# A change to a kernel

A Trainium2 kernel in raw Bass. Each change is traced through the code before it is run; then its result is given, and at the end why.

## The inputs

From the reference program:

~~~python
D_MODEL = 1024
BATCH = 1
SEQ = 1024
DEPTH = 1
DEC_BATCH = 8
DEC_SEQ = 8
PAST_LEN = 8192
PAGE_SIZE = 128
RW_HEAD = 64
RW_HEADS = D_MODEL // 128
RW_DIM = RW_HEADS * RW_HEAD
RW_DECAY_LORA = 64
RW_A_LORA = 64
RW_GATE_LORA = 128
RW_LN_EPS = 64e-5
RW_COLS = 3 * RW_DIM + RW_DECAY_LORA + RW_A_LORA + RW_GATE_LORA
SSM_DIM = D_MODEL
SSM_HEAD = 64
SSM_HEADS = SSM_DIM // SSM_HEAD
SSM_GROUPS = 2
SSM_STATE = 128
SSM_CONV = 4
SSM_CHUNK = 128
SSM_CONV_DIM = SSM_DIM + 2 * SSM_GROUPS * SSM_STATE
SSM_COLS = SSM_DIM + SSM_CONV_DIM + SSM_HEADS
GATE_COLS = 2 * D_MODEL
IN_COLS = RW_COLS + SSM_COLS + GATE_COLS
PEER_HEADS = 8
PEER_NKEYS = 128
PEER_EXPERTS = PEER_NKEYS * PEER_NKEYS
PEER_TOPK = 16
PEER_DKEY = 256
PEER_BLOCK = 128
NORM_EPS = 1e-6
kernel_name = 'rwkv7_mamba2_peer_hybrid_step'
~~~

The reference program's inputs, by name, type and shape:

~~~text
x_prompt: float32 [1, 1024, 1024]
x_sample: float32 [8, 8, 1024]
c_prompt: float32 [1, 1024]
c_sample: float32 [8, 1024]
state_shift: float32 [1, 8, 1024]
state_wkv: float32 [1, 8, 8, 64, 64]
state_conv: float32 [1, 8, 3, 1536]
state_ssm: float32 [1, 8, 16, 64, 128]
w_ada: float32 [1, 1024, 6144]
b_ada: float32 [1, 6144]
norm1_g: float32 [1, 1024]
w_in: float32 [1, 1024, 6416]
rw_mu: float32 [1, 1792]
rw_w0: float32 [1, 512]
rw_w2: float32 [1, 64, 512]
rw_a0: float32 [1, 512]
rw_a2: float32 [1, 64, 512]
rw_g2: float32 [1, 128, 512]
rw_k_k: float32 [1, 512]
rw_k_a: float32 [1, 512]
rw_r_k: float32 [1, 8, 64]
rw_ln_w: float32 [1, 512]
rw_ln_b: float32 [1, 512]
ssm_conv_w: float32 [1, 4, 1536]
ssm_conv_b: float32 [1, 1536]
ssm_dt_bias: float32 [1, 16]
ssm_A_log: float32 [1, 16]
ssm_D: float32 [1, 16]
ssm_norm_w: float32 [1, 1024]
w_pa: float32 [1, 512, 1024]
w_pb: float32 [1, 1024, 1024]
w_out: float32 [1, 1024, 1024]
norm2_g: float32 [1, 1024]
peer_wq: float32 [1, 1024, 2048]
peer_keys: float32 [1, 8, 2, 128, 128]
peer_u: float32 [1, 16384, 1024]
peer_v: float32 [1, 16384, 1024]
final_g: float32 [1024]
w_ada_f: float32 [1024, 2048]
b_ada_f: float32 [2048]
~~~

## The kernel

This version passes the check below. Parts that the changes do not touch are left out, as marked.

~~~python
from contextlib import ExitStack
import numpy as np
import concourse.bass as bass
from concourse import mybir
F32 = mybir.dt.float32
F32R = mybir.dt.float32r
I32 = mybir.dt.int32
U32 = mybir.dt.uint32
ALU = mybir.AluOpType
ACT = mybir.ActivationFunctionType
AX = mybir.AxisListType
P = 128
# ... lines 13 to 19 left out
NCOND = 1 + NSEQ
# ... lines 21 to 23 left out
SH, SD, SG, SN = 16, 64, 2, 128
# ... lines 25 to 31 left out
CL = 64
# ... lines 33 to 59 left out
        self.sem, self.steps, self.n, self.lead = sem, list(steps), len(steps), lead
# ... lines 61 to 86 left out
        self.nc, self.ctx, self.io, self.sems, self.old = nc, ctx, io, [], []
    def sem(self, name):
        self.sems.append(self.nc.alloc_semaphore(name=name))
        return self.sems[-1]
# ... lines 91 to 104 left out
def scale_gain(k, at, g):
    return k.nc.vector.scalar_tensor_tensor(out=k.mod[:, at:at + 8, :], in0=k.mod[:, at:at + 8, :], scalar=1.0,
                                            in1=bc(k.par[:, PCOLS[g]].unsqueeze(2), [P, 8, NCOND]),
                                            op0=ALU.add, op1=ALU.mult)
def phase_start(k, pj, low_at):
    nc, io = k.nc, k.io
    NSMP = NSEQ * DSEQ
    xh, xl = pj.xh, pj.xl
    with ExitStack() as ctx:
        sb = lambda n, s, dt=F32: ctx.enter_context(nc.sbuf_tensor(n, s, dt))
        cT = k.cT
        ce = sb("ce", [P, KC, NCOND])
        w = [sb(f"ada_w{i}", [P, KC, 512]) for i in range(2)]
        row = [sb(f"ada_row{i}", [NCOND, 512]) for i in range(2)]
# ... lines 119 to 153 left out
        with nc.Block() as block:
# ... lines 155 to 174 left out
            def _(act):
                act.wait_ge(s_c, 16)
                nc.scalar.activation(ce[:, :, :], cT[:, :, :], ACT.Exp, scale=-1.0).then_inc(s_exp, 1)
                def row_copy(g):
# ... lines 179 to 181 left out
                    nc.scalar.activation(row[g % 2][:, :], ps[g % 2][0:NCOND, :], ACT.Copy).then_inc(s_row, 1)
# ... lines 183 to 202 left out
                nc.scalar.activation(k.shift_out[:, :, 1:NCOND], xe[:, :, 1 + SEQ + DSEQ:TX:DSEQ + 1], ACT.Copy).then_inc(s_last, 1)
# ... lines 204 to 229 left out
            def _(pe):
                def group(g):
# ... lines 232 to 234 left out
                    for kc in range(KC):
                        mm = nc.tensor.matmul(ps[g % 2][0:NCOND, :], cT[:, kc, :], w[g % 2][:, kc, :],
                                              start=kc == 0, stop=kc == KC - 1)
                    mm.then_inc(s_mm, 1)
                def turn(g):
# ... lines 240 to 242 left out
                    for m in range(4):
                        mm = nc.tensor.matmul(pst[g % 2][:, m * NCOND:(m + 1) * NCOND], row[g % 2][:, m * P:(m + 1) * P],
                                              k.ident[0:NCOND, 0:NCOND], start=True, stop=True)
# ... lines 246 to 261 left out
            def _(dve):
# ... lines 263 to 282 left out
                for g in range(G):
                    dve.wait_ge(s_turn, g + 1)
                    v.tensor_tensor(k.mod[:, 4 * g:4 * g + 4, :], pst[g % 2][:, 0:4 * NCOND].rearrange("p (m c) -> p m c", m=4),
                                    bc(k.par[:, 4 * g:4 * g + 4].unsqueeze(2), [P, 4, NCOND]), ALU.add).then_inc(s_mod, 1)
# ... lines 287 to 289 left out
                def modulate(kc):
# ... lines 291 to 294 left out
                    v.tensor_tensor(smp_in(kc), smp_in(kc), bc(a[:, 1:NCOND].unsqueeze(2), [P, NSEQ, DSEQ]),
                                    ALU.mult).then_inc(*MO.inc("samples_scaled"))
                    dve.wait_ge(MO.sem, MO.done("samples_scaled", kc))
                    v.tensor_tensor(smp(kc)[:, :, 1:1 + DSEQ], smp_in(kc), bc(b[:, 1:NCOND].unsqueeze(2), [P, NSEQ, DSEQ]),
# ... lines 299 to 415 left out
        io = self.k.io
# ... lines 417 to 441 left out
def phase_inputs(k, pj):
    nc, io = k.nc, k.io
    with ExitStack() as ctx:
# ... lines 445 to 452 left out
        new = c_.take(P, NXBC, NCOND, PADP)
# ... lines 454 to 472 left out
        s_out = [k.sem(f"cv_out{i}_stored") for i in range(2)]
# ... lines 474 to 497 left out
        with nc.Block() as block:
# ... lines 499 to 594 left out
            def _(act):
# ... lines 596 to 606 left out
                for i in range(2):
                    act.sem_inc(s_out[i], 32)
# ... lines 609 to 612 left out
                with act.Fori(0, NXBC // 2) as r:
                    for h in range(2):
# ... lines 615 to 622 left out
                        ac.activation(new[:, bass.ds(m, 1), 1:NCOND, :].rearrange("p a s t -> p (a s) t"), smp[:, :, DSEQ:],
                                      ACT.Copy).then_inc(*CA.inc("new"))
                        act.wait_ge(CD.sem, CD.now("tap3", m))
                        act.wait_ge(s_out[h], 32 * r + 32)
                        ac.activation(sg[h][:, 0:CONV_OUT], acc[h][:, 0:CONV_OUT], ACT.Sigmoid).then_inc(*CA.inc("sigmoid"))
                        act.wait_ge(CD.sem, CD.now("silu", m))
                        act.dma_start(io["xbc"][m][:, 0:SEQ], sg[h][:, 0:SEQ]).then_inc(s_out[h], 16)
                        act.dma_start(io["xbc"][m][:, SEQ:T].rearrange("p (s t) -> p s t", s=NSEQ),
                                      conv_sample_view(sg[h])[:, :, 0:DSEQ]).then_inc(s_out[h], 16)
# ... lines 632 to 636 left out
                for h in range(2):
                    act.wait_ge(s_out[h], 32 * (NXBC // 2) + 32)
# ... lines 639 to 950 left out
        after = lambda *steps: [f"{s}_0" for s in steps]
# ... lines 952 to 959 left out
class RwSampleInput:
    def __init__(self, k, ctx):
        right = lambda n, s: ctx.enter_context(k.nc.sbuf_tensor(f"rws_{n}", s, F32, side="right"))
        self.k, self.in5, self.S = k, right("in", [P, 5, NPAIR, CL]), right("state", [P, NSEQ, NPAIR, CL])
        self.s_in = k.sem("rws_loaded")
    def load(self, eng):
        io = self.k.io
        eng.dma_start(self.in5[:, :, :, :], io["rwc"][NCH]).then_inc(self.s_in, 16)
        eng.dma_start(self.S[:, :, :, :], io["wkvT"].rearrange("s p a v -> p s a v")).then_inc(self.s_in, 16)
# ... lines 969 to 976 left out
        self.s_in = [k.sem(f"sp_rows{i}_loaded") for i in range(2)]
    def load_x(self, eng, c):
        tok = slice(c * SL, (c + 1) * SL)
        eng.dma_start(self.inx[c % 3][:, :, :], self.k.io["xbc"][:, :, tok].rearrange("a p t -> p a t")).then_inc(self.s_x[c % 3], 16)
    def load_rows(self, eng, c):
        tok, h = slice(c * SL, (c + 1) * SL), c % 2
        rows = self.k.io["ssd_rows"]
        eng.dma_start(self.rows[h][:, :, :], rows[:, :, tok]).then_inc(self.s_in[h], 16)
        one_row = rows[:, 1:2, tok].rearrange("h o t -> o h t")
        eng.dma_start(self.csb[h][:, :, :], bc(one_row, [P, SH, SL])).then_inc(self.s_in[h], 16)
    def load_d(self, eng):
        for q, part in enumerate(halves()):
            eng.dma_start(self.d[part, :], bc(self.k.io["ssm_D"][q:q + 1, :], [64, KC])).then_inc(self.k.s_d, 16)
def phase_rw_prompt(k, rws, ssd):
    nc, io = k.nc, k.io
    BANK_Y, BANK_S, BANK_MOD = 0, 1, 2
    with ExitStack() as ctx:
        b = RwBuffers(k, ctx, "rwc", LEVELS, (0, 1), [], [], [], sets=2)
        PE, AC, DV = b.PE, b.AC, b.DV
        each = lambda steps: [f"{s}_{h}" for h in range(2) for s in steps]
        PS = Progress(k.sem("rwc_pe_state"), *each(["rhs", "u", "row", "y", "s", "turn"]))
        AS = Progress(k.sem("rwc_act_state"), *each(["u", "row", "y"]))
        DS = Progress(k.sem("rwc_dve_state"), *[f"{s}_{h}" for h in range(2) for s in ("rhs", "s_add", "s", "mod")])
        sb = lambda n, s: ctx.enter_context(nc.sbuf_tensor(f"rwc_{n}", s, F32))
        in5 = [k.first_chunk] + [sb(f"in{i}", [P, 5, NPAIR, CL]) for i in range(1, 4)]
        S = sb("state", [P, NPAIR, CL])
        y = [sb(f"y{i}", [P, NPAIR, CL]) for i in range(2)]
        ada_at = nc.sbuf_base
        wa, wal = zip(*[(sb(f"ada{i}", [P, KC, ADA_STEP * P]), k.twin(f"rwc_ada_low{i}", [P, KC, ADA_STEP * P])) for i in range(2)])
        wah = [ctx.enter_context(nc.sbuf_tensor(f"rwc_ada_high{i}", [P, KC, ADA_STEP * P], F32R)) for i in range(2)]
        cond = ctx.enter_context(nc.sbuf_tensor("rwc_cond", [P, KC, 2 * NCOND], F32R))
        fold = sb("fold", [2 * NCOND, NCOND])
        s_in = [k.s_first_chunk] + [k.sem(f"rwc_in{i}_loaded") for i in range(1, 4)]
        s_wa = [k.sem(f"rwc_ada{i}_loaded") for i in range(2)]
        s_mod = k.sem("rwc_gains_scaled")
        s_y = [k.sem(f"rwc_y{i}_stored") for i in range(2)]
        s_wkv = k.sem("rwc_state_stored")
        s_rows_copied = k.sem("rwc_v_rows_copied")
        s_init = k.sem("rwc_state_zeroed")
        s_cond = k.sem("rwc_cond_split")
        s_ah = k.sem("rwc_ada_high_made")
        s_al = k.sem("rwc_ada_low_made")
        heads = [(p_, rows) for p_ in range(NPAIR) for rows in halves()]
        four = lambda bank: b.ps[:, bank, 0:256].rearrange("p (a t) -> p a t", a=4)
        ACOLS = ADA_STEP * P
        row = sb("ada_row", [2 * NCOND, ACOLS])
        rowp = b.ps[0:2 * NCOND, BANK_MOD, 0:ACOLS]
        modp = b.ps[:, BANK_MOD, ACOLS:ACOLS + ADA_STEP * NCOND].rearrange("p (m c) -> p m c", m=ADA_STEP)
        R = NCH // 2
        levels = DSEQ.bit_length() - 1
        bs = RwSampleBuffers(k, ctx, b, b.sets[R % 2][0], levels)
# ... lines 1028 to 1034 stand in the diff
        def since(eng, S_, step, r):
            if r >= 0:
                eng.wait_ge(S_.sem, S_.done(step, r))
        with nc.Block() as block:
            @block.sync
            def _(sp):
                def load_in(c):
                    sp.dma_start(in5[c % 4][:, :, :, :], io["rwc"][c]).then_inc(s_in[c % 4], 16)
                def load_ada(c):
                    sp.dma_start(wa[c % 2][:, :, :], io["w_ada_rest"][c]).then_inc(s_wa[c % 2], 16)
                load_in(1)
                for c in range(2):
                    load_ada(c)
                for c in range(2, 4):
                    load_in(c)
                for c in range(NCH):
                    r, h = c // 2, c % 2
                    for i in range(COPY_CHUNK):
                        copy_rows(k, sp, COPY_CHUNK * c + (k.copied + i), s_rows_copied)
                    if c == NCH - 6:
                        rws.load(sp)
                    if c == NCH - 4:
                        for i in range(2):
                            ssd.load_x(sp, i)
                        ssd.load_rows(sp, 1)
                        ssd.load_d(sp)
                    if c == NCH - 2:
                        sp.wait_ge(PS.sem, PS.done("y_0", R - 2))
                        ssd.load_rows(sp, 0)
                    if c + 2 < NCH:
                        sp.wait_ge(PS.sem, PS.done(f"row_{h}", r))
                        load_ada(c + 2)
                    if c + 4 < NCH:
                        sp.wait_ge(PS.sem, PS.done(f"y_{h}", r))
                        load_in(c + 4)
                    sp.wait_ge(AS.sem, AS.done(f"y_{h}", r))
                    sp.dma_start(io["rw_y"][c], y[h][:, :, :]).then_inc(s_y[h], 16)
                sp.wait_ge(DS.sem, DS.done("s_1", R - 1))
                sp.dma_start(io["wkv_out"][0], S[:, :, :]).then_inc(s_wkv, 16)
                sp.wait_ge(bs.AC.sem, bs.AC.done("y_0"))
                sp.dma_start(io["rw_y"][NCH], bs.y[:, :, :]).then_inc(s_out, 16)
                sp.wait_ge(bs.DV.sem, bs.DV.done("s_0"))
                sp.dma_start(io["wkv_out"][1:NCOND].rearrange("s p a v -> p s a v"), rws.S[:, :, :, :]).then_inc(s_out, 16)
# ... lines 1078 to 1084 stand in the diff
                g = nc.gpsimd
                g.tensor_copy(cond[:, :, 0:NCOND], k.cT[:, :, :]).then_inc(s_cond, 1)
                g.tensor_tensor(fold[:, :], k.ident[0:2 * NCOND, 0:NCOND], k.ident[0:2 * NCOND, NCOND:2 * NCOND], ALU.add).then_inc(s_cond, 1)
                pool.wait_ge(s_cond, 2)
                g.tensor_tensor(cond[:, :, NCOND:2 * NCOND], k.cT[:, :, :], cond[:, :, 0:NCOND].bitcast(F32), ALU.subtract).then_inc(s_cond, 1)
                for c in range(NCH):
                    pool.wait_ge(s_wa[c % 2], 16 * (c // 2) + 16)
                    for kc in range(KC):
                        g.tensor_copy(wah[c % 2][:, kc, :], wa[c % 2][:, kc, :]).then_inc(s_ah, 1)
                    for kc in range(KC):
                        pool.wait_ge(s_ah, KC * c + kc + 1)
                        g.tensor_tensor(wal[c % 2][:, kc, :], wa[c % 2][:, kc, :], wah[c % 2][:, kc, :].bitcast(F32),
                                        ALU.subtract).then_inc(s_al, 1)
                    if c == 1:
                        k.clear_retired()
            @block.tensor
            def _(pe):
                def state_part(r):
                    at = at_of(pe, r)
                    for h, ch in enumerate(b.sets[r % 2]):
                        x = in5[(2 * r + h) % 4]
                        rest = (nc.tensor.matmul(rowp, cond[:, kc, :], part[:, kc, :], start=kc == 0 and part is wah[h],
                                                 stop=kc == KC - 1 and part is wal[h])
                                for kc in range(KC) for part in (wah[h], wal[h]))
                        if h:
                            at(DS, "s_0")
                        elif r:
                            since(pe, DS, "s_1", r - 1)
                        else:
                            pe.wait_ge(s_init, 1)
                        for p_, rows in heads:
                            nc.tensor.matmul(four(BANK_U)[rows, p_, :], ch.mt[rows, p_, 128:192], ch.tok[rows, 2, p_, :],
                                             start=True, stop=False)
                            mm = nc.tensor.matmul(four(BANK_U)[rows, p_, :], x[rows, KA, p_, :], S[rows, p_, :],
                                                  start=False, stop=True)
                        mm.then_inc(*PS.inc(f"rhs_{h}"))
                        yield
                        at(DS, f"rhs_{h}")
                        for p_, rows in heads:
                            mm = nc.tensor.matmul(four(BANK_U)[rows, p_, :], ch.xy[rows, p_, 1, :], b.rhs[rows, p_, :],
                                                  start=True, stop=True)
                        mm.then_inc(*PS.inc(f"u_{h}"))
                        pe.wait_ge(s_al, KC * (2 * r + h + 1))
                        pe.wait_ge(s_cond, 3)
                        if h:
                            at(DS, "mod_0")
                        else:
                            since(pe, DS, "mod_1", r - 1)
                            if r + 1 < R:
                                since(pe, DV, "t0_1", r + 1)
# ... lines 1135 to 1148 left out
                        for p_, rows in heads:
                            o_ = four(BANK_Y)[rows, p_, :]
                            nc.tensor.matmul(o_, S[rows, p_, :], x[rows, RB, p_, :], start=True, stop=False)
# ... lines 1152 to 1175 left out
                def sample_matrix_part():
                    pe.wait_ge(rws.s_in, 32)
# ... lines 1178 to 1181 left out
                    yield from rw_matrix_pe(k, bs, bs.chunk, rws.in5, levels, wait_of(pe))
                def sample_state_part():
                    ch, kr, St = bs.chunk, bs.kr, rws.S
# ... lines 1185 to 1260 left out
            def _(dve):
                v = nc.vector
                def state_part(r):
                    at = at_of(dve, r)
                    for h in range(2):
# ... lines 1266 to 1276 left out
                        v.tensor_tensor(S[:, :, :], four(BANK_S), S[:, :, :], ALU.add).then_inc(*DS.inc(f"s_add_{h}"))
                        at(DS, f"s_add_{h}")
                        v.tensor_tensor(S[:, :, :], S[:, :, :], bc(k.lam_end[:, :, c:c + 1], [P, NPAIR, CL]),
# ... lines 1280 to 1282 left out
                        v.tensor_tensor(k.mod[:, tiles, :], modp, bc(k.par[:, tiles].unsqueeze(2), [P, ADA_STEP, NCOND]),
# ... lines 1284 to 1287 left out
                v.memset(S[:, :, :], 0.0).then_inc(s_init, 1)
                def sample_inputs_masked():
                    dve.wait_ge(rws.s_in, 32)
                    n = 2 * NPAIR // KR_PIECES
                    src = rws.in5[:, 0:2, :, :].rearrange("p q a t -> p (q a) t").unsqueeze(2)
# ... lines 1293 to 1296 left out
                def sample_state_part():
                    ch, St = bs.chunk, rws.S
# ... lines 1299 to 1313 left out
                    at(bs.DV, "s_add")
                    for p_ in range(NPAIR):
                        last = v.tensor_tensor(St[:, :, p_, :], St[:, :, p_, :],
                                               bc(k.lam_end[:, p_, NCH:NCH + NSEQ].unsqueeze(2), [P, NSEQ, CL]), ALU.mult)
                    last.then_inc(*bs.DV.inc("s_0"))
                sample_parts = lambda: [rw_matrix_dve(k, bs, bs.chunk, 1, levels, wait_of(dve)), sample_inputs_masked()]
                in_turn(matrix_parts(0))
                for r in range(R):
                    in_turn([state_part(r)] + (matrix_parts(r + 1) if r + 1 < R else sample_parts()))
                sample_state_part()
                dve.wait_ge(DS.sem, DS.done("mod_1", R - 1))
                scale_gain(k, SC2, "norm2_g").then_inc(s_mod, 1)
                scale_gain(k, SCF, "final_g").then_inc(s_mod, 1)
def phase_ssd_prompt(k, ssd, smp, ob, d, z):
    nc, io = k.nc, k.io
    with ExitStack() as ctx:
        sb = lambda n, s: ctx.enter_context(nc.sbuf_tensor(f"sp_{n}", s, F32))
        two = lambda n, s: [sb(f"{n}{i}", s) for i in range(2)]
        inx, rows, csb, s_x, s_in = ssd.inx, ssd.rows, ssd.csb, ssd.s_x, ssd.s_in
        col = two("col", [P, 3, SH])
        cb = two("cb", [P, SG, SL])
        btok = two("btok", [P, SG, SN])
        xt = two("xt", [P, SH, SD])
        xd = two("xd", [P, SH, SD])
        w = two("w", [P, SH, SL])
        ce = two("ce", [P, SH, SL])
        end = two("end", [P, SH])
        S = sb("state", [P, SH, SD])
        ps = ctx.enter_context(nc.psum_tensor("sp_ps", [P, 8, 512], F32))
        cview = ps[:, 0, 0:3 * SH].rearrange("p (q h) -> p q h", q=3)
        bcv = ps[:, 1, :].rearrange("p (i g m) -> p i g m", i=2, g=SG)
        xv = ps[:, 2:4, :].rearrange("p a b -> p (a b)").rearrange("p (h m) -> p h m", h=SH)
        yv = ps[:, 4:6, :].rearrange("p a b -> p (a b)").rearrange("p (a l) -> p a l", a=KC)
        s_S = k.sem("sp_state_zeroed")
        s_out = k.sem("sp_state_stored")
        PF = Progress(k.sem("sp_pe_front"), "col", "bc", "x")
        PB = Progress(k.sem("sp_pe_back"), "y", "s")
        AF = Progress(k.sem("sp_act"), "excs", "col", "btok", "fall", "dec")
        DF = Progress(k.sem("sp_dve_front"), "cb", "x", "xd", "end", "ce", "w")
        DB = Progress(k.sem("sp_dve_back"), "skip", "decay", "s")
        tok = lambda c: slice(c * SL, (c + 1) * SL)
        with nc.Block() as block:
            @block.sync
            def _(sp):
                for c in range(2, NSC):
                    if c >= 3:
                        sp.wait_ge(DB.sem, DB.done("skip", c - 3))
                    ssd.load_x(sp, c)
                    sp.wait_ge(PF.sem, PF.done("col", c - 2))
                    sp.wait_ge(AF.sem, AF.done("dec", c - 2))
# ... lines 1364 to 1369 stand in the diff
            @block.tensor
            def _(pe):
                def front(c):
                    h = c % 2
                    pe.wait_ge(s_in[h], 32 * (c // 2 + 1))
                    pe.wait_ge(s_x[c % 3], 16 * (c // 3 + 1))
                    if c:
                        pe.wait_ge(AF.sem, AF.done("btok", c - 1))
                        pe.wait_ge(DF.sem, DF.done("x", c - 1))
                    for i in range(3):
                        mm = nc.tensor.matmul(cview[:, i, :], rows[h][:, i, :], k.ident[0:SH, 0:SH], start=True, stop=True)
                    mm.then_inc(*PF.inc("col"))
                    for g in range(SG):
                        nc.tensor.matmul(bcv[:, 0, g, :], inx[c % 3][:, 8 + g, :], inx[c % 3][:, 10 + g, :], start=True, stop=True)
                        mm = nc.tensor.transpose(bcv[:, 1, g, :], inx[c % 3][:, 8 + g, :], k.ident[:, :])
                    mm.then_inc(*PF.inc("bc"))
                    for i in range(KC):
                        mm = nc.tensor.transpose(xv[:, 2 * i:2 * i + 2, :].rearrange("p h m -> p (h m)"), inx[c % 3][:, i, :], k.ident[:, :])
                    mm.then_inc(*PF.inc("x"))
                def back(c):
                    h = c % 2
                    if c:
                        pe.wait_ge(DB.sem, DB.done("s", c - 1))
                    else:
                        pe.wait_ge(s_S, 1)
                    pe.wait_ge(DF.sem, DF.done("w", c))
                    for i in range(SH):
                        o_ = yv[64 * (i % 2):64 * (i % 2) + 64, i // 2, :]
                        nc.tensor.matmul(o_, xt[h][:, i, :], w[h][:, i, :], start=True, stop=False)
                        mm = nc.tensor.matmul(o_, S[:, i, :], ce[h][:, i, :], start=False, stop=True)
                    mm.then_inc(*PB.inc("y"))
                    pe.wait_ge(AF.sem, AF.done("btok", c))
                    for g in range(SG):
                        mm = nc.tensor.matmul(ps[:, 6 + g, :], btok[h][:, g, :], xd[h][:, 8 * g:8 * g + 8, :].rearrange("p h m -> p (h m)"),
                                              start=True, stop=True)
                    mm.then_inc(*PB.inc("s"))
                front(0)
                for c in range(NSC):
                    if c + 1 < NSC:
                        front(c + 1)
                    back(c)
            @block.scalar
            def _(act):
                a = nc.scalar
                for c in range(NSC):
                    h = c % 2
                    act.wait_ge(s_in[h], 32 * (c // 2 + 1))
                    if c >= 2:
                        act.wait_ge(PB.sem, PB.done("s", c - 2))
                        act.wait_ge(DF.sem, DF.done("xd", c - 2))
                    a.activation(ce[h][:, :, :], csb[h][:, :, :], ACT.Exp).then_inc(*AF.inc("excs"))
                    act.wait_ge(PF.sem, PF.done("col", c))
                    a.activation(col[h][:, 0:2, :], cview[:, 0:2, :], ACT.Copy)
                    a.activation(col[h][:, 2, :], cview[:, 2, :], ACT.Exp).then_inc(*AF.inc("col"))
                    act.wait_ge(PF.sem, PF.done("bc", c))
                    a.activation(btok[h][:, :, :], bcv[:, 1, :, :], ACT.Copy).then_inc(*AF.inc("btok"))
                    act.wait_ge(AF.sem, AF.done("col", c))
                    for i in range(SH):
                        last = a.activation(w[h][:, i, :], csb[h][:, i, :], ACT.Relu, scale=-1.0, bias=col[h][:, 1, i:i + 1])
                    last.then_inc(*AF.inc("fall"))
                    act.wait_ge(AF.sem, AF.done("fall", c))
                    a.activation(w[h][:, :, :], w[h][:, :, :], ACT.Exp, scale=-1.0).then_inc(*AF.inc("dec"))
            @block.vector
            def _(dve):
                v = nc.vector
                def front(c):
                    h = c % 2
                    dve.wait_ge(AF.sem, AF.done("btok", c))
                    v.tensor_tensor(cb[h][:, :, :], bcv[:, 0, :, :], bc(k.ssd_mask[:, :].unsqueeze(1), [P, SG, SL]),
                                    ALU.mult).then_inc(*DF.inc("cb"))
                    dve.wait_ge(PF.sem, PF.done("x", c))
                    if c >= 2:
                        dve.wait_ge(PB.sem, PB.done("s", c - 2))
                    v.tensor_tensor(xt[h][:, :, :], xv, bc(col[h][:, 0, :].unsqueeze(2), [P, SH, SD]), ALU.mult).then_inc(*DF.inc("x"))
                    dve.wait_ge(DF.sem, DF.done("x", c))
                    v.tensor_tensor(xd[h][:, :, :], xt[h][:, :, :], bc(col[h][:, 2, :].unsqueeze(2), [P, SH, SD]), ALU.mult).then_inc(*DF.inc("xd"))
                    v.tensor_copy(end[h][:, :], ce[h][:, :, SL - 1]).then_inc(*DF.inc("end"))
                    dve.wait_ge(DF.sem, DF.done("end", c))
                    for g in range(SG):
                        hh = slice(8 * g, 8 * g + 8)
                        last = v.tensor_tensor(ce[h][:, hh, :], ce[h][:, hh, :], bc(inx[c % 3][:, 10 + g:11 + g, :], [P, 8, SL]), ALU.mult)
                    last.then_inc(*DF.inc("ce"))
                    dve.wait_ge(AF.sem, AF.done("dec", c))
                    for g in range(SG):
                        hh = slice(8 * g, 8 * g + 8)
                        last = v.tensor_tensor(w[h][:, hh, :], w[h][:, hh, :], bc(cb[h][:, g:g + 1, :], [P, 8, SL]), ALU.mult)
                    last.then_inc(*DF.inc("w"))
                def back(c):
                    h = c % 2
                    dve.wait_ge(PB.sem, PB.done("y", c))
                    for i in range(KC):
                        last = v.scalar_tensor_tensor(out=ob[:, i, tok(c)], in0=inx[c % 3][:, i, :], scalar=d[:, i:i + 1], in1=yv[:, i, :],
                                                      op0=ALU.mult, op1=ALU.add)
                    last.then_inc(*DB.inc("skip"))
                    v.tensor_tensor(S[:, :, :], S[:, :, :], bc(end[h][:, :].unsqueeze(2), [P, SH, SD]), ALU.mult).then_inc(*DB.inc("decay"))
                    dve.wait_ge(DB.sem, DB.done("decay", c))
                    dve.wait_ge(PB.sem, PB.done("s", c))
                    for g in range(SG):
                        sv = S[:, 8 * g:8 * g + 8, :]
                        last = v.tensor_tensor(sv, sv, ps[:, 6 + g, :].rearrange("p (h m) -> p h m", h=8), ALU.add)
                    last.then_inc(*DB.inc("s"))
                v.memset(S[:, :, :], 0.0).then_inc(s_S, 1)
                dve.wait_ge(s_S, 1)
                dve.wait_ge(k.s_d, 32)
                front(0)
                for c in range(NSC):
                    if c + 1 < NSC:
                        front(c + 1)
                    back(c)
def load_z(k, eng, z):
    for i in range(KC):
        (_, zp), (_, zs) = predecessor_views(k.io["proj"][Z0 + i])
        op, os = token_views(z[:, i, :])
        eng.dma_start(op, zp).then_inc(k.s_z[i // 4], 16)
        eng.dma_start(os, zs).then_inc(k.s_z[i // 4], 16)
class SsdSampleInput:
    def __init__(self, k):
        L = NSEQ * DSEQ
        self.k = k
        self.inx, self.rows = k.lasting("ss_in", [P, NXBC, L]), k.lasting("ss_rows", [SH, 3, L])
        self.csb = k.lasting("ss_cs_all", [P, SH, L])
        self.s_in = k.sem("ss_in_loaded")
    def load(self, eng):
        io = self.k.io
        eng.dma_start(self.inx[:, :, :], io["xbc"][:, :, SEQ:T].rearrange("a p t -> p a t")).then_inc(self.s_in, 16)
        eng.dma_start(self.rows[:, :, :], io["ssd_rows"][:, :, SEQ:T]).then_inc(self.s_in, 16)
        one_row = io["ssd_rows"][:, 1:2, SEQ:T].rearrange("h o t -> o h t")
        eng.dma_start(self.csb[:, :, :], bc(one_row, [P, SH, NSEQ * DSEQ])).then_inc(self.s_in, 16)
class FirstMergeWeights:
    def __init__(self, k):
        self.k = k
        self.wa, self.wal = k.lasting("mg_wa0", [P, NPAIR, P]), k.twin("mg_wa0_rounded", [P, NPAIR, P])
        self.wb, self.wbl = k.lasting("mg_wb0", [P, KC, P]), k.twin("mg_wb0_rounded", [P, KC, P])
        self.s_w = k.sem("mg_w0_loaded")
    def load(self, eng, m, wa, wb, sem):
        eng.dma_start(wa[:, :, :], self.k.io["w_pa"][m]).then_inc(sem, 16)
        eng.dma_start(wb[:, :, :], self.k.io["w_pb"][m]).then_inc(sem, 16)
def rw_post_load(k, eng, p_, y, gate, bonus):
    h = p_ % 2
    eng.dma_start(y[h][:, :].rearrange("p (c t) -> p c t", t=CL),
                  k.io["rw_y"][:, :, p_, :].rearrange("c p t -> p c t")).then_inc(k.s_rw_in[h], 16)
    eng.dma_start(gate[h][:, :], k.io["rw_gate"][p_]).then_inc(k.s_rw_in[h], 16)
    eng.dma_start(bonus[h][:, :], k.io["rw_bonus"][p_]).then_inc(k.s_rw_in[h], 16)
def phase_ssd_samples_and_post(k, smp, oa, ob, d, z, mw):
    nc, io = k.nc, k.io
    L = NSEQ * DSEQ
    GT = KC // SG
    with ExitStack() as ctx:
        sb = lambda n, s: ctx.enter_context(nc.sbuf_tensor(f"ss_{n}", s, F32))
        inx, rows, csb = smp.inx, smp.rows, smp.csb
        y, gate, bonus = ([sb(f"{n}{i}", [P, T]) for i in range(2)] for n in ("y", "gate", "bonus"))
        S = sb("state", [P, NSEQ, SH, SD])
        col = sb("col", [P, 3, SH])
        cb = sb("cb", [P, SG, L])
        btok = sb("btok", [P, SG, SN])
        arena = sb("arena", [P, 3 * T])
        heads_of = lambda at, n: arena[:, at:at + SH * n].rearrange("p (h m) -> p h m", h=SH)
        xt, w, ce = heads_of(0, SD), heads_of(SH * SD, L), heads_of(SH * (SD + L), L)
# ... lines 1528 to 1541 left out
        s_out = k.sem("ss_state_stored")
# ... lines 1543 to 1561 left out
        with nc.Block() as block:
            @block.sync
            def _(sp):
                rw_post_load(k, sp, 0, y, gate, bonus)
                sp.dma_start(S[:, :, :, :].rearrange("p s h m -> p s (h m)"), io["ssmT"].rearrange("s n m -> n s m")).then_inc(s_S, 16)
# ... lines 1567 to 1571 left out
                for s0 in range(0, NSEQ, 2):
                    sp.wait_ge(s_add, 2 * (s0 + 2))
                    sp.dma_start(io["ssm_out"][1 + s0:3 + s0].rearrange("s n m -> n s m"),
                                 S[:, s0:s0 + 2, :, :].rearrange("p s h m -> p s (h m)")).then_inc(s_out, 16)
                sp.wait_ge(s_out, 16 * (NSEQ // 2))
            @block.gpsimd
            def _(pool):
# ... lines 1579 to 1584 left out
                for s in range(NSEQ):
                    nc.gpsimd.tensor_tensor(S[:, s, :, :], S[:, s, :, :], bc(end[:, s, :].unsqueeze(2), [P, SH, SD]),
                                            ALU.mult).then_inc(s_dec, 1)
            @block.tensor
            def _(pe):
# ... lines 1590 to 1607 left out
                def heads(lo, hi):
                    for i in range(lo, hi):
                        o_ = yv[64 * (i % 2):64 * (i % 2) + 64, i // 2, :]
                        nc.tensor.matmul(o_, xt[0:L, i, :], w[0:L, i, :], start=True, stop=False)
                        for s in range(NSEQ):
                            t = slice(DSEQ * s, DSEQ * s + DSEQ)
                            mm = nc.tensor.matmul(o_[:, t], S[:, s, i, :], ce[:, i, t], start=False, stop=s == NSEQ - 1)
# ... lines 1615 to 1748 left out
            def _(dve):
# ... lines 1750 to 1776 left out
                def add_state(s):
                    dve.wait_ge(s_dec, s + 1)
                    for g in range(SG):
                        n = 2 * s + g
                        sv = S[:, s, 8 * g:8 * g + 8, :]
# ... lines 1782 to 1837 left out
def phase_merge(k, oa, ob, x1, xa, rounded, rstd, mw):
    nc, io = k.nc, k.io
    oa_r, ob_r, x1_r, xa_r = rounded
    as_f = lambda ap: ap.bitcast(F32)
    with ExitStack() as ctx:
# ... lines 1843 to 1878 left out
        s_out = k.sem("mg_out_matmul")
# ... lines 1880 to 1884 left out
        with nc.Block() as block:
            @block.sync
            def _(sp):
# ... lines 1888 to 1914 left out
                for m in range(KC):
                    if m + 4 < KC:
                        sp.wait_ge(s_out, m + 1)
# ... lines 1918 to 1930 left out
            def _(pe):
# ... lines 1932 to 1953 left out
                for m in range(KC):
# ... lines 1955 to 1959 left out
                    product(pf[m % 2], woh[m % 4], wol[m % 4], ob_r[:, :, :], merged_r[:, :, :], KC,
                            lambda kc: pe.wait_ge(s_ml, kc + 1) if m == 0 else None).then_inc(s_out, 1)
# ... lines 1962 to 2015 left out
            def _(dve):
# ... lines 2017 to 2042 left out
                def scale(m):
# ... lines 2044 to 2048 left out
                    v.tensor_tensor(smp, smp, bc(a[:, 1:NCOND].unsqueeze(2), [P, NSEQ, DSEQ]), ALU.mult).then_inc(s_a, 1)
                for m in range(KC):
                    dve.wait_ge(s_out, m + 1)
# ... lines 2052 to 2060 left out
def add_gated(k, dve, x, y, tmp, gate_at, sem, base):
# ... lines 2062 to 2066 left out
    v.tensor_tensor(ts, ys, bc(g[:, 1:NCOND].unsqueeze(2), [P, NSEQ, DSEQ]), ALU.mult).then_inc(sem, 1)
# ... lines 2068 to 2076 left out
def phase_scores(k, early, x1, rstd, xg, xd, val, idx):
    nc, io = k.nc, k.io
    NQ = 2 * PH
    with ExitStack() as ctx:
# ... lines 2081 to 2105 left out
        with nc.Block() as block:
# ... lines 2107 to 2206 left out
            def _(dve):
# ... lines 2208 to 2212 left out
                def scaled(kc):
# ... lines 2214 to 2217 left out
                    v.tensor_tensor(smp, smp, bc(b[:, 1:NCOND].unsqueeze(2), [P, NSEQ, DSEQ]), ALU.add).then_inc(*NR.inc("samples"))
# ... lines 2219 to 2551 left out
    nc, io = k.nc, k.io
# ... lines 2553 to 2701 left out
    nc, io = k.nc, k.io
# ... lines 2703 to 2963 left out
def phase_final(k, acc, acc_tok):
    nc, io = k.nc, k.io
    with ExitStack() as ctx:
# ... lines 2967 to 2982 left out
        with nc.Block() as block:
# ... lines 2984 to 3025 left out
            def _(dve):
                v = nc.vector
                dense = SEQ - TG
                for m in range(KC):
# ... lines 3030 to 3032 left out
                    v.tensor_tensor(smp(tmp[:, :]), smp(acc[:, m, dense:TD]), bc(gt[:, 1:NCOND].unsqueeze(2), [P, NSEQ, DSEQ]),
# ... lines 3034 to 3044 left out
                def samples(m):
# ... lines 3046 to 3048 left out
                    v.tensor_tensor(part, part, bc(a[:, 1:NCOND].unsqueeze(2), [P, NSEQ, DSEQ]), ALU.mult).then_inc(s_ys, 1)
                    dve.wait_ge(s_ys, 2 * m + 1)
                    v.tensor_tensor(part, part, bc(b[:, 1:NCOND].unsqueeze(2), [P, NSEQ, DSEQ]), ALU.add).then_inc(s_ys, 1)
                for m in range(KC):
                    v.tensor_tensor(y[:, m, :], x[:, m, :], rstd[:, :], ALU.mult).then_inc(s_n, 1)
                    if m:
                        samples(m - 1)
                samples(KC - 1)
def program(nc, io):
    with ExitStack() as ctx:
        k = Core(nc, ctx, io)
        for name, shape in (("proj", (PROJ_TILES + 1, P, TX)), ("rwc", (NCH + 1, P, 5, NPAIR, CL)),
                            ("rw_gate", (NPAIR, P, T)), ("rw_bonus", (NPAIR, P, T)), ("rw_y", (NCH + 1, P, NPAIR, CL)),
                            ("xbc", (NXBC, P, T)), ("ssd_rows", (SH, 3, T)), ("x1", (P, KC, T)),
                            ("weights", (NTB, NK, NK, TB)), ("expert_rows", (NK, NK, ROW))):
            io[name] = nc.dram_tensor(name, shape, F32, kind="Internal").ap()
        k.copied = NK - COPY_CHUNK * NCH
        k.par = k.lasting("par", [P, NPAR])
        k.mod = k.lasting("mod", [P, 64, NCOND])
        k.ident = k.lasting("ident", [P, P])
        k.ones = k.lasting("ones", [P, P])
        k.const = k.lasting("const", [P, 4])
        k.shift_sb = k.lasting("shift_sb", [P, KC, NSEQ])
        until_scores = ExitStack()
        with ExitStack() as until_merge:
            k.ctx = until_merge
            k.pairones = k.lasting("pairones", [P, P])
            k.cT = k.lasting("cT", [P, KC, NCOND])
            k.lam_end = k.lasting("lam_end", [P, NPAIR, NCH + NSEQ])
            k.mt_mask = k.lasting("mt_mask", [P, 2, 4, CL])
            k.lv_mask = k.lasting("lv_mask", [P, LEVELS, 2, CL])
            k.ident2 = k.lasting("ident2", [P, 2, CL])
            k.seq_cols = k.lasting("seq_cols", [P, NSEQ, CL])
            k.seq_rows = k.lasting("seq_rows", [P, NSEQ])
            k.ssd_mask = k.lasting("ssd_mask", [P, SL])
            k.ssd_mask_smp = k.lasting("ssd_mask_smp", [CL, CL])
            k.shift_out = k.lasting("shift_out", [P, KC, NCOND])
            first_ctx = ExitStack()
            csb0 = first_ctx.enter_context(nc.sbuf_tensor("sp_cs_all0", [P, SH, SL], F32, side="right"))
            k.first_chunk = csb0[:, :, :].rearrange("p h l -> p (h l)")[:, 0:5 * NPAIR * CL].rearrange("p (q a t) -> p q a t", q=5, a=NPAIR)
            k.s_first_chunk = k.sem("rwc_in0_loaded")
            with nc.sbuf_tensor("xe_high", [P, KC, TXE], F32R) as xh, nc.sbuf_tensor("xe_low", [P, KC, TXE], F32R) as xl, \
                    ExitStack() as pj_ctx:
                low_at = nc.sbuf_base - 4 * KC * TXE
                pj = Projection(k, pj_ctx, xh, xl)
                phase_start(k, pj, low_at)
                k.retire(k.s_first_chunk, k.s_shift_out, *pj.sems)
                phase_inputs(k, pj)
            k.retire(k.s_first_chunk)
            d = k.lasting("ssd_d", [P, KC])
            k.s_d = k.sem("ssd_d_loaded")
            k.s_z = [k.sem(f"ssd_z{i}_loaded") for i in range(2)]
# ... lines 3101 to 3106 stand in the diff
            oa, oa_r = k.lasting("oa", [P, NPAIR, T]), k.twin("oa_rounded", [P, NPAIR, T])
            ob, ob_r = k.lasting("ob", [P, KC, T]), k.twin("ob_rounded", [P, KC, T])
            mw, smp = FirstMergeWeights(k), SsdSampleInput(k)
            with nc.sbuf_tensor("ssd_z", [P, KC, T], F32) as z:
                with first_ctx, ssd_ctx:
                    phase_ssd_prompt(k, ssd, smp, ob, d, z)
                k.retire(k.s_d, *k.s_z, *k.s_rw_in, mw.s_w, smp.s_in)
                phase_ssd_samples_and_post(k, smp, oa, ob, d, z, mw)
            x1 = until_scores.enter_context(nc.sbuf_tensor("x1_sb", [P, KC, T], F32, side="right"))
            x1_r = k.twin("x1_rounded", [P, KC, T], nc.sbuf_top)
            rstd = until_scores.enter_context(nc.sbuf_tensor("norm2_rstd", [P, T], F32, side="right"))
            with nc.sbuf_tensor("mg_oa_high", [P, NPAIR, T], F32, side="right") as xa:
                xa_r = k.twin("mg_oa_high_rounded", [P, NPAIR, T], nc.sbuf_top)
                phase_merge(k, oa, ob, x1, xa, (oa_r, ob_r, x1_r, xa_r), rstd, mw)
        early_ctx = ExitStack()
        with ExitStack() as mixer:
            sb = lambda n, shape, dt=F32: mixer.enter_context(nc.sbuf_tensor(n, shape, dt))
            xd = [sb(f"x_dense_{n}", [P, KC, TD], F32R) for n in ("high", "low")]
            where = sb("where", [P, GTILES, PH * TOPK], U32)
            gates = sb("gates", [P, GTILES, PH * TOPK])
            early = EarlyGroups(k, NK)
            early.shared_buffers(mixer)
            k.v_first_at = nc.sbuf_base + 4 * (KC * TD + GTILES * D + 8 * D + 2 * NTB * TB)
            k.v_first = [nc.alloc_sbuf_tensor_at(f"ex_v{s}", [P, D], dtype=F32, offset=k.v_first_at + 4 * D * s) for s in range(2)]
            k.s_v_first = [k.sem(f"ex_v{s}_loaded") for s in range(2)]
            with nc.sbuf_tensor("x_gathered_high", [P, KC, TG], F32R) as xgh, \
                    nc.sbuf_tensor("x_gathered_low", [P, KC, TG], F32R) as xgl:
                xg = [xgh, xgl]
                with nc.sbuf_tensor("selT", [P, 3, TD], F32) as selT:
                    early.buffers(early_ctx, xg)
                    with nc.sbuf_tensor("val", [P, NTILE, 2 * PH, TOPK], F32) as val, \
                            nc.sbuf_tensor("idx", [P, NTILE, 2 * PH, TOPK], U32) as idx:
                        with until_scores:
                            phase_scores(k, early, x1, rstd, xg, xd, val, idx)
                        early.more_buffers(early_ctx)
                        phase_topk(k, early, val, idx, selT, where, gates)
                    with early_ctx:
                        phase_spread(k, early, selT)
            acc = sb("acc", [P, KC, TD])
            acc_tok = sb("acc_tok", [P, GTILES, D])
            phase_experts(k, early, xd, where, gates, acc, acc_tok)
            phase_final(k, acc, acc_tok)
def _rows(a, tiles):
    return np.ascontiguousarray(a.reshape(tiles, P, -1).transpose(1, 0, 2))
def _cols(v):
    return v.reshape(-1, P).T
def _weight(a):
    kk, m = a.shape
    return np.ascontiguousarray(a.reshape(kk // P, P, m // P, P).transpose(2, 1, 0, 3))
def _arrays(x):
# ... lines 3157 to 3199 left out
_OUTS = {"shift_out": (P, KC, NCOND), "y_out": (P, KC, T), "wkv_out": (NCOND, P, NPAIR, RD),
         "conv_out": (P, NXBC, NCOND, CONVK - 1), "ssm_out": (NCOND, SN, SH * SD)}
def kernel(**inputs):
# ... lines 3203 to 3207 left out
    arrays, io = {}, {}
    for name, a in _arrays(inputs).items():
        arrays["in_" + name] = a
        io[name] = nc.dram_tensor("in_" + name, a.shape, _mybir.dt.from_np(a.dtype), kind="ExternalInput").ap()
    for name, shape in _OUTS.items():
        io[name] = nc.dram_tensor("out_" + name, shape, F32, kind="ExternalOutput").ap()
# ... lines 3214 to 3219 left out
    wkv = got["wkv_out"].reshape(NCOND, 2, RD, NPAIR, RD).transpose(0, 3, 1, 4, 2).reshape(NCOND, RH, RD, RD)
    conv = unrow(got["conv_out"].reshape(P, NXBC, NCOND * (CONVK - 1))).reshape(-1, NCOND, CONVK - 1).transpose(1, 2, 0)
    ssm = got["ssm_out"].reshape(NCOND, SN, SH, SD).transpose(0, 2, 3, 1)
# ... lines 3223 to 3226 left out
~~~

## The check

Each version is built for the chip and then run in the instruction-level simulator with its race detector on. The run must end, and the outputs must be finite and agree with the reference within bounds. A version can fail by a data race, a semaphore race, a deadlock, NaN or inf, wrong values, a read of memory that it has not written, or a refusal by the build. The simulator fills memory that was never written with NaN and refuses most reads of bytes that still belong to an earlier tile.

## Change 1, to the kernel above

~~~diff
--- before.py
+++ after.py
@@ -1028,7 +1028,7 @@
         um = nc.alloc_sbuf_tensor_at("rws_um", [P, 2, NPAIR, NSEQ, CL], dtype=F32, offset=ada_at)
         KR_PIECES = 4
         BANK_YS, SBANK = 2, (0, 1, 3, 4)
-        s_out = k.sem("rws_stored")
+        s_out = k.s_rw_stored
         wait_of = lambda eng: (lambda S_, step: eng.wait_ge(S_.sem, S_.done(step)))
         def at_of(eng, r):
             return lambda S_, step: eng.wait_ge(S_.sem, S_.done(step, r))
@@ -1078,7 +1078,6 @@
                 for h in range(2):
                     sp.wait_ge(s_y[h], 16 * R)
                 sp.wait_ge(s_wkv, 16)
-                sp.wait_ge(s_out, 32)
                 sp.wait_ge(s_rows_copied, 16 * COPY_CHUNK * NCH)
             @block.gpsimd
             def _(pool):
@@ -1364,6 +1363,7 @@
                     ssd.load_rows(sp, c)
                 smp.load(sp)
                 load_z(k, sp, z)
+                sp.wait_ge(k.s_rw_stored, 32)
                 sp.wait_ge(DB.sem, DB.done("s", NSC - 1))
                 sp.dma_start(io["ssm_out"][0], S[:, :, :].rearrange("p h m -> p (h m)")).then_inc(s_out, 16)
                 sp.wait_ge(s_out, 16)
@@ -3101,6 +3101,7 @@
             k.s_rw_in = [k.sem(f"ro_in{i}_loaded") for i in range(2)]
             ssd_ctx = ExitStack()
             ssd = SsdInput(k, ssd_ctx, d, csb0)
+            k.s_rw_stored = k.sem("rws_stored")
             with ExitStack() as rws_ctx:
                 rws = RwSampleInput(k, rws_ctx)
                 phase_rw_prompt(k, rws, ssd)
~~~

### Trace

1. The hunks, in order.
 - Hunk 1: in `phase_rw_prompt`, `s_out` becomes `k.s_rw_stored` in place of a local semaphore.
 - Hunk 2: `sp.wait_ge(s_out, 32)` leaves the end of that phase's sync stream.
 - Hunk 3: `sp.wait_ge(k.s_rw_stored, 32)` enters `phase_ssd_prompt`, sync queue, after `load_z`.
 - Hunk 4: the semaphore is created in `program` before `rws_ctx`.
 - The memory concerned is what the two stores read, `bs.y` and `rws.S`, and what they write, `rw_y[NCH]` and `wkv_out[1:]`.

2. Hunk 4, lifetime. Is the name there before use, and can a clear hit it? `k.s_rw_stored = k.sem(...)` precedes the call to `phase_rw_prompt`. The earlier `k.retire(k.s_first_chunk)` runs before its creation, and the next printed retire follows `phase_ssd_prompt`. `k.clear_retired()` at c == 1 in the Pool stream works on what was retired earlier. The name is sound.

3. Hunk 1, counts. Two stores each give 16: `rw_y[NCH]` with `.then_inc(s_out, 16)` and `wkv_out[1:NCOND]` with `.then_inc(s_out, 16)`. The total is 32, and the only wait is for 32, so the wait can be met only by both stores in full. In `phase_ssd_prompt` the local `s_out = k.sem("sp_state_stored")` is another semaphore. No ambiguous count and no deadlock follows.

4. Hunk 2, what the removed wait kept. It held the sync engine until both DMAs had read their SBUF sources. The remaining waits are on `s_y`, `s_wkv` and `s_rows_copied`: different semaphores. The rows copied and `s_wkv` belong to DMAs issued before these two stores, so the waits on them say nothing of these stores. At the block's end both reads may still be in flight.

5. Who owns those bytes next? `rws_ctx` closes right after `phase_rw_prompt(k, rws, ssd)`, so `rws.S` is free, and so are the buffers of the phase's `ctx`. The question is whether `phase_ssd_prompt` allocates over `rws.S`, so a sum is needed. T = 1088, NSEQ = 8, NPAIR = 4, SL = 128.
 - Right side, top down from about 208 KiB, here counted as 212992: `csb0` 8192; the `SsdInput` buffers, whose constructor is left out. Its uses imply three `inx` of 12*128*4 = 18432, two `rows` of 1536 and a second `csb` of 8192. They outlive `rws_ctx` and end before the lasting `oa` and `ob`, which fits the right side. Sum 37888, giving 175104.
 - Below it `rws_in` 5120 gives 169984, then `rws_state` 8*4*64*4 = 8192. So `rws.S` lies at about 161792..169984.

6. Left side in `phase_ssd_prompt`. Lasting tiles (`mod` 2304, `lv_mask` about 3072, `mt_mask` 2048, `seq_cols` 2048 and the small ones) come to about 14000. `oa` 17408, `ob` 34816, merge weights 6144, sample input 7936 and `z` 34816 bring it to about 115100. Then `col` 384, `cb` 2048, `btok` 2048, `xt` 8192, `xd` 8192 and `w` 16384 bring it to about 152400. `ce` is two of 8192, so `ce1` lies at about 160500..168700, `end` after it, `sp_state` at about 168900..173000. The total with the right side is about 210900, which fits.
 - `ce1` covers most of `rws.S`, and `sp_state` appears to cover its end. The offsets carry some hundreds of bytes of uncertainty, but `ce1` against an 8192-byte range is robust to that.

7. Is the first write to those bytes ordered after the store? The writers are `v.memset(S[:, :, :], 0.0)` on DVE, with no wait ahead of it in the block, and at c = 1 `a.activation(ce[h][:, :, :], csb[h][:, :, :], ACT.Exp)` on ACT. The latter waits for `s_in[1]` only, a load issued back at `c == NCH - 4`; the waits under `if c >= 2` do not apply. Neither queue waits on `k.s_rw_stored`.

8. Hunk 3, does the new wait help? It stands on the sync queue after the loop to `NSC`, `smp.load` and `load_z`. The loop already waits on `PF` "col" and `AF` "dec" of c-2, so it is passed only after compute has written `ce`. It gates just the final `ssm_out` store and the block's end, too late for step 7. It does protect the later `rw_y` read in `rw_post_load`, so that DRAM path closes.

9. `bs.y` is placed in left-out code, on released memory if it belongs to `ctx`. It may add a second overlap with `z` or an sp tile, but nothing printed fixes its address.

10. Forecast: the names, counts and DRAM order hold. The fault is the `wkv_out` DMA reading `rws.S` while ACT writes `ce1` (and DVE zeroes `sp_state`) over it with no ordering. The race detector should report that before any value is compared. The remaining doubt is the exact layout.

Verdict before the run: it fails with a data race (chance of passing: 8 in 100).

### Result

The version read memory that it had not written, or went out of bounds.

~~~text
RuntimeError: Attempt to read data for sbuf tensor rws_state (id: 59) accessed memory that's potentially conflicting with
  - sp_state (line 1329, 
~~~

## Why change 1 failed

Another version passed the same check. Against the failing version (the hunks that bear on the fault; one other is left out):

~~~diff
--- before.py
+++ after.py
@@ -1028,7 +1028,7 @@
         um = nc.alloc_sbuf_tensor_at("rws_um", [P, 2, NPAIR, NSEQ, CL], dtype=F32, offset=ada_at)
         KR_PIECES = 4
         BANK_YS, SBANK = 2, (0, 1, 3, 4)
-        s_out = k.s_rw_stored
+        s_out = k.sem("rws_y_stored")
         wait_of = lambda eng: (lambda S_, step: eng.wait_ge(S_.sem, S_.done(step)))
         def at_of(eng, r):
             return lambda S_, step: eng.wait_ge(S_.sem, S_.done(step, r))
@@ -1074,10 +1074,11 @@
                 sp.wait_ge(bs.AC.sem, bs.AC.done("y_0"))
                 sp.dma_start(io["rw_y"][NCH], bs.y[:, :, :]).then_inc(s_out, 16)
                 sp.wait_ge(bs.DV.sem, bs.DV.done("s_0"))
-                sp.dma_start(io["wkv_out"][1:NCOND].rearrange("s p a v -> p s a v"), rws.S[:, :, :, :]).then_inc(s_out, 16)
+                sp.dma_start(io["wkv_out"][1:NCOND].rearrange("s p a v -> p s a v"), rws.S[:, :, :, :]).then_inc(k.s_rw_stored, 16)
                 for h in range(2):
                     sp.wait_ge(s_y[h], 16 * R)
                 sp.wait_ge(s_wkv, 16)
+                sp.wait_ge(s_out, 16)
                 sp.wait_ge(s_rows_copied, 16 * COPY_CHUNK * NCH)
             @block.gpsimd
             def _(pool):
@@ -1363,7 +1364,6 @@
                     ssd.load_rows(sp, c)
                 smp.load(sp)
                 load_z(k, sp, z)
-                sp.wait_ge(k.s_rw_stored, 32)
                 sp.wait_ge(DB.sem, DB.done("s", NSC - 1))
                 sp.dma_start(io["ssm_out"][0], S[:, :, :].rearrange("p h m -> p (h m)")).then_inc(s_out, 16)
                 sp.wait_ge(s_out, 16)
@@ -1417,6 +1417,8 @@
                     if c >= 2:
                         act.wait_ge(PB.sem, PB.done("s", c - 2))
                         act.wait_ge(DF.sem, DF.done("xd", c - 2))
+                    if c == 1:
+                        act.wait_ge(k.s_rw_stored, 16)
                     a.activation(ce[h][:, :, :], csb[h][:, :, :], ACT.Exp).then_inc(*AF.inc("excs"))
                     act.wait_ge(PF.sem, PF.done("col", c))
                     a.activation(col[h][:, 0:2, :], cview[:, 0:2, :], ACT.Copy)
@@ -1443,6 +1445,8 @@
                     v.tensor_tensor(xt[h][:, :, :], xv, bc(col[h][:, 0, :].unsqueeze(2), [P, SH, SD]), ALU.mult).then_inc(*DF.inc("x"))
                     dve.wait_ge(DF.sem, DF.done("x", c))
                     v.tensor_tensor(xd[h][:, :, :], xt[h][:, :, :], bc(col[h][:, 2, :].unsqueeze(2), [P, SH, SD]), ALU.mult).then_inc(*DF.inc("xd"))
+                    if c == 0:
+                        dve.wait_ge(k.s_rw_stored, 16)
                     v.tensor_copy(end[h][:, :], ce[h][:, :, SL - 1]).then_inc(*DF.inc("end"))
                     dve.wait_ge(DF.sem, DF.done("end", c))
                     for g in range(SG):
@@ -1468,10 +1472,10 @@
                         sv = S[:, 8 * g:8 * g + 8, :]
                         last = v.tensor_tensor(sv, sv, ps[:, 6 + g, :].rearrange("p (h m) -> p h m", h=8), ALU.add)
                     last.then_inc(*DB.inc("s"))
+                front(0)
                 v.memset(S[:, :, :], 0.0).then_inc(s_S, 1)
                 dve.wait_ge(s_S, 1)
                 dve.wait_ge(k.s_d, 32)
-                front(0)
                 for c in range(NSC):
                     if c + 1 < NSC:
                         front(c + 1)
~~~

The message names the pair: a read of `rws_state` met bytes of `sp_state`. The reader is the DMA `sp.dma_start(io["wkv_out"][1:NCOND]...` from `rws.S`. Removing `sp.wait_ge(s_out, 32)` let the phase end with that DMA outstanding. `rws_ctx` then released the buffer, and `phase_ssd_prompt` placed `S = sb("state", [P, SH, SD])` over part of it. The likely trigger is `v.memset(S[:, :, :], 0.0)`, DVE's first instruction there, with no wait before it. The moved wait sits on the sync queue after the load loop and gates neither DVE nor ACT.

In the first kernel the removed wait protected the same memset. The repair puts `front(0)` before the memset. That call now contains `dve.wait_ge(k.s_rw_stored, 16)` ahead of the `end` copy, so DVE queue order covers `end` and `sp_state`; ACT waits at `c == 1` before `ce1`. The state store has its own semaphore, so 16 can mean only that store. The tiles still share bytes, but their first writes now follow the store.

The deciding rule is the checker's refusal of a read whose bytes belong to another tile. The check words it for an earlier tile's bytes, and the message applies it to a read through the earlier tile of bytes that a later tile has taken. The Trainium skill's DMA page makes the full completion count the guarantee that the transfer is done, so on a chip `wkv_out` could take zeros or later data (not run).

The trace in hindsight. Step 10 went wrong: "The race detector should report that before any value is compared." Steps 4 to 7 had the cause and even the named pair, but the kind of failure was assumed. The check lists refused reads beside data races, and the late access here is a read, through the old handle `rws_state`, which the message reports as such a refusal.

Step 10 also ranked ACT's `ce1` write first, though step 7 had noted that the memset has "no wait ahead of it". ACT reaches `ce1` only at c = 1, after `PF` "col" and other waits of c = 0.

The sums recount: 37888 bytes on the right and 5120 of `rws_in` put `rws_state` at about 161792 to 169984, and `sp_state` begins near 168900, an estimate. Step 7 missed the `end` writes, also near that range.

The `ce1` overlap is a real second hazard by that estimate; the passing version gates it on ACT. Step 9's `bs.y` doubt is answered there by `sp.wait_ge(s_out, 16)` at the phase's end.

To carry over. When a store's completion wait moves past the release of its source buffer, find the first writer of each tile laid over those bytes and require that it is ordered behind a wait for the store, as the passing version does on the writer's own queue. Under this checker, the late read through the old tile can be refused as a foreign-tile read instead of being reported as a data race.
